# A change to a kernel

A Trainium2 kernel in Tile for eight cores. Each change is traced through the code before it is run; then its result is given, and at the end why.

## The inputs

From the reference program:

~~~python
D_MODEL = 1024
BATCH = 1
SEQ = 512
DEPTH = 1
SSD_EXPAND = 2
D_INNER = SSD_EXPAND * D_MODEL
SSD_HEAD_DIM = 64
SSD_HEADS = D_INNER // SSD_HEAD_DIM
SSD_GROUPS = 8
SSD_STATE = 128
SSD_CONV = 5
SSD_CHUNK = 128
CONV_DIM = D_INNER + 2 * SSD_GROUPS * SSD_STATE
ATTN_HEAD_DIM = 64
ATTN_Q_HEADS = D_MODEL // ATTN_HEAD_DIM
ATTN_KV_HEADS = 4
ATTN_WIDTH = ATTN_Q_HEADS * ATTN_HEAD_DIM
KV_WIDTH = ATTN_KV_HEADS * ATTN_HEAD_DIM
WINDOW = 128
BLOCK = 128
N_BUCKETS = 32
MAX_DISTANCE = 128
D_FF = 4 * D_MODEL
EPS = 1e-6
IN_SPLITS = (D_INNER, CONV_DIM, 2 * SSD_HEADS, ATTN_WIDTH, KV_WIDTH, KV_WIDTH, 2 * D_MODEL)
N_IN = sum(IN_SPLITS)
kernel_name = 'hybrid_ssd_swa_encoder'
_drawn_inputs = setup_float32
def setup_float32(seed: int = 0) -> dict:
    key = jax.random.key(0)
    ks = jax.random.split(key, 24)
    f32 = jnp.float32
    nrm = lambda k, shape, s: jax.random.normal(k, shape, f32) * s
    gain = lambda k, shape: 1.0 + 0.05 * jax.random.normal(k, shape, f32)
    dt0 = jnp.exp(jax.random.uniform(ks[10], (DEPTH, 2, SSD_HEADS), f32, math.log(1e-3), math.log(1e-1)))
    return {
        'x': jax.random.normal(ks[0], (BATCH, SEQ, D_MODEL), f32),
        'pre_mix_norm': gain(ks[1], (DEPTH, D_MODEL)),
        'w_in': nrm(ks[2], (DEPTH, D_MODEL, N_IN), D_MODEL ** -0.5),
        'b_gate': nrm(ks[3], (DEPTH, 2 * D_MODEL), 0.1),
        'conv_w': nrm(ks[4], (DEPTH, SSD_CONV, 1, CONV_DIM), SSD_CONV ** -0.5),
        'conv_b': nrm(ks[5], (DEPTH, CONV_DIM), 0.02),
        'dt_bias': dt0 + jnp.log(-jnp.expm1(-dt0)),
        'a_log': jnp.log(jax.random.uniform(ks[6], (DEPTH, 2, SSD_HEADS), f32, 1.0, 16.0)),
        'd_skip': gain(ks[7], (DEPTH, SSD_HEADS)),
        'ssd_norm': gain(ks[8], (DEPTH, D_INNER)),
        'w_ssd_out': nrm(ks[9], (DEPTH, D_INNER, D_MODEL), D_INNER ** -0.5),
        'attn_sink': nrm(ks[11], (DEPTH, ATTN_Q_HEADS), 0.5),
        'rel_bias_table': nrm(ks[12], (N_BUCKETS, ATTN_Q_HEADS), 0.5),
        'w_attn_out': nrm(ks[13], (DEPTH, ATTN_WIDTH, D_MODEL), ATTN_WIDTH ** -0.5),
        'w_o': nrm(ks[14], (DEPTH, D_MODEL, D_MODEL), D_MODEL ** -0.5),
        'post_mix_norm': gain(ks[15], (DEPTH, D_MODEL)),
        'pre_mlp_norm': gain(ks[16], (DEPTH, D_MODEL)),
        'w_mlp_in': nrm(ks[17], (DEPTH, D_MODEL, D_FF), D_MODEL ** -0.5),
        'w_mlp_out': nrm(ks[18], (DEPTH, D_FF, D_MODEL), D_FF ** -0.5),
        'post_mlp_norm': gain(ks[19], (DEPTH, D_MODEL)),
    }
def setup_float32(seed=0):
    import zlib
    import numpy as np
    out = dict(_drawn_inputs(seed))
    spreads = {}
    factors = {'d_skip': 3.011, 'attn_sink': 8.0, 'conv_b': 2.76}
    for name, (base, spread) in spreads.items():
        noise = np.random.default_rng([zlib.crc32(name.encode()), seed]).standard_normal(out[name].shape)
        drawn = base * np.exp(spread * noise) if base else spread * noise
        out[name] = __import__('jax').numpy.asarray(drawn.astype(out[name].dtype))
    for name, factor in factors.items():
        out[name] = (out[name] * factor).astype(out[name].dtype)
    return out
def setup_inputs():
    return {k: jnp.asarray(v).astype(jnp.bfloat16) for k, v in setup_float32(0).items()}
~~~

## The kernel

This version passes the check below. Lines that stand in the diff are not repeated here, as marked.

~~~python
from concourse import mybir
import concourse.bass as bass
import numpy as np
import ml_dtypes
BF = mybir.dt.bfloat16
F32 = mybir.dt.float32
OP = mybir.AluOpType
AF = mybir.ActivationFunctionType
AX = mybir.AxisListType
ALL = ("core_a", "core_b", "hbm")
NEG = -1e30
EPS = 1e-6
W_X, W_B, W_C, W_DT, W_Q, W_K, W_V, W_G = 2048, 4096, 5120, 6144, 6208, 7232, 7488, 7744
BUCKET_START = [0, 1, 2, 3, 4, 5, 6, 7, 8, 12, 16, 23, 32, 46, 64, 91]
def input_shard_spec():
    return {
        "w_mlp_in": (None, None, ALL),
        "w_mlp_out": (None, ALL, None),
        "ssd_norm": (None, ALL),
        "d_skip": (None, ALL),
        "rel_bias_table": (None, ALL),
        "attn_sink": (None, ALL),
        "dt_bias": (None, None, ALL),
        "a_log": (None, None, ALL),
    }
def _constants():
    i = np.arange(128)
    ident = np.eye(128)
    upper = (i[:, None] <= i[None, :]).astype(np.float64)
    lower = (i[:, None] >= i[None, :]).astype(np.float64)
    mask_f = np.where(i[None, :] >= i[:, None], 0.0, NEG)
    mask_b = np.where(i[None, :] <= i[:, None], 0.0, NEG)
    ones = np.ones((128, 128))
    sel = np.zeros((128, 8, 128))
    for dh in range(8):
        sel[dh, dh, :] = 1.0
        sel[8 + dh, dh, :] = 1.0
    ind = np.zeros((128, 8, 4))
    for hl in range(2):
        for c in range(4):
            for dh in range(8):
                ind[hl * 32 + c * 8 + dh, dh, c] = 1.0
    hot = np.zeros((128, 512))
    for m in range(511):
        rel = m - 255
        n = abs(rel)
        if n > 128:
            hot[32, m] = NEG
        else:
            b = max(k for k in range(16) if BUCKET_START[k] <= n)
            hot[b + (16 if rel > 0 else 0), m] = 1.0
    parts = [ident, upper, lower, mask_f, mask_b, ones, ones / 256.0, ones / 1024.0,
             sel.reshape(128, -1), ind.reshape(128, -1), hot]
    offs, at = [], 0
    for p in parts:
        offs.append((at, at + p.shape[1]))
        at += p.shape[1]
    return np.concatenate(parts, 1).astype(ml_dtypes.bfloat16), offs
def kernel(tc, ins, outs):
    nc = tc.nc
    V, S, G, T = nc.vector, nc.scalar, nc.gpsimd, nc.tensor
    GROUP = [list(range(8))]
    pid = nc.partition_id()
    consts, offs = _constants()
    cdram = nc.inline_tensor(consts, name="consts")
    x = ins["x"][0]
    w_in = ins["w_in"][0].rearrange("(k p) c -> p k c", p=128)
    with tc.sbuf_pool(name="sb", bufs=1) as sb, \
            tc.sbuf_pool(name="wk", bufs=2) as wk, \
            tc.psum_pool(name="pm", bufs=4) as pm, \
            tc.psum_pool(name="pt", bufs=2) as pt, \
            tc.psum_pool(name="pa", bufs=2) as pa, \
            tc.tile_pool(name="dr", bufs=1, space=bass.MemoryType.DRAM) as dr:
        def mm(shape=(128, 512), dt=F32):
            return pm.tile(list(shape), dt, name="mm")
        def tp(shape, dt=BF):
            return pt.tile(list(shape), dt, name="tp")
        def at(shape=(128, 512), dt=F32):
            return pa.tile(list(shape), dt, name="at")
        xh = sb.tile([128, 2, 4, 1024], BF, name="xh", tag="a16")
        xt, hn = xh[:, 0], xh[:, 1]
# ... lines 82 to 88 stand in the diff
        sel = C(8).rearrange("p (d s) -> p d s", d=8)
        ind = C(9).rearrange("p (d c) -> p d c", d=8)
        hot = C(10)
        prow = sb.tile([128, 128], BF, name="prow")
        G.memset(prow[:], 0.0)
        cw = ins["conv_w"][0, :, 0, :]
# ... lines 95 to 112 stand in the diff
        wz = sb.tile([128, 8, 256], BF, name="wz", tag="w4b")
        wg = sb.tile([128, 8, 2, 128], BF, name="wg", tag="w4c")
        wq = sb.tile([128, 8, 128], BF, name="wq")
        wkk = sb.tile([128, 8, 2, 64], BF, name="wkk")
        wvd = sb.tile([128, 8, 72], BF, name="wvd")
# ... lines 118 to 148 stand in the diff
        w1h = [sb.tile([128, 8, 256], BF, name="w1h%d" % i, tag="w4" + "ab"[i]) for i in range(2)]
        w2 = sb.tile([128, 4, 1024], BF, name="w2")
        def bulk(out, name):
            nc.sync.dma_start(out=out, in_=ins[name][0].rearrange("(k p) c -> p k c", p=128))
        bulk(wao[:], "w_attn_out")
        bulk(wso[:], "w_ssd_out")
        bulk(wo[:], "w_o")
        for i in range(2):
            nc.sync.dma_start(out=w1h[i][:], in_=ins["w_mlp_in"][0].rearrange("(k p) c -> p k c", p=128)[:, :, 256 * i:256 * i + 256])
# ... lines 158 to 191 stand in the diff
                V.tensor_scalar(out=dg[:, t, k, :], in0=ident, scalar1=pf[:, 5 * t + k:5 * t + k + 1],
                                scalar2=None, op0=OP.mult)
        bgh = sb.tile([128, 2], F32, name="bgh")
# ... lines 195 to 261 stand in the diff
        V.scalar_tensor_tensor(out=dtv[:], in0=dtr[:], scalar=0.0, in1=dtl[:], op0=OP.max, op1=OP.add)
        ea = sm("ea", F32, (128, 8))
        S.activation(ea[:], small[:, 8:16], AF.Exp)
        av, ah, al = sm("av"), sm("ah", BF), sm("al", BF)
        V.scalar_tensor_tensor(out=av[:], in0=dtv[:], scalar=-1.0, in1=ea[:].unsqueeze(1).broadcast_to([128, 4, 8]), op0=OP.mult, op1=OP.mult)
        V.tensor_copy(ah[:], av[:])
        V.tensor_tensor(out=al[:], in0=av[:], in1=ah[:], op=OP.subtract)
        dtm, lndt = sm("dtm"), sm("lndt")
        V.tensor_scalar(out=dtm[:], in0=dtv[:], scalar1=1e-18, scalar2=None, op0=OP.max)
        S.activation(lndt[:], dtm[:], AF.Ln)
        csp = tp([128, 2, 4, 8], F32)
        for d, tri in ((0, upper), (1, lower)):
            for n, src in enumerate((ah, al)):
                T.matmul(csp[:, 0, :, 4 * d:4 * d + 4], tri, src[:, :, 4 * d:4 * d + 4], start=n == 0, stop=n == 1)
        for n, src in enumerate((ah, al)):
            T.matmul(csp[:, 1], ones1, src[:], start=n == 0, stop=n == 1)
        cs = sm("cs", F32, (128, 2, 4, 8))
        V.tensor_copy(cs[:], csp[:])
        cshl = sm("cshl", BF, (128, 4, 16))
        V.tensor_copy(cshl[:, :, 0:8], cs[:, 0])
        V.tensor_tensor(out=cshl[:, :, 8:16], in0=cs[:, 0], in1=cshl[:, :, 0:8], op=OP.subtract)
        sbias, bhl = sm("sbias"), sm("bhl", BF, (128, 2, 4, 8))
        V.tensor_tensor(out=sbias[:], in0=lndt[:], in1=cs[:, 0], op=OP.subtract)
        V.tensor_copy(bhl[:, 0], sbias[:])
        V.tensor_tensor(out=bhl[:, 1], in0=sbias[:], in1=bhl[:, 0], op=OP.subtract)
        wsum, wexp, dec = sm("wsum"), sm("wexp", BF), sm("dec")
        V.tensor_tensor(out=wsum[:], in0=sbias[:], in1=cs[:, 1], op=OP.add)
        S.activation(wexp[:], wsum[:], AF.Exp)
        S.activation(dec[:], cs[:, 1], AF.Exp)
        crp = tp([16, 4, 128])
        for c in range(4):
            T.transpose(crp[:, c, :], cshl[:, c, :], ident)
        csr = sm("csr", BF, (16, 512))
        V.tensor_copy(csr[:], crp[:].rearrange("p a b -> p (a b)"))
        brp = tp([64, 128])
# ... lines 297 to 302 stand in the diff
            for t in range(3):
                T.transpose(xp[:, t, :], xc[:, t, c * 128:(c + 1) * 128], ident)
            V.tensor_copy(xtok[:, c], xp[:])
        xw = sb.tile([128, 4, 2, 4, 64], BF, name="xw")
        for c in range(4):
            for d in range(2):
                if (d == 0 and c == 3) or (d == 1 and c == 0):
                    continue
                G.tensor_tensor(out=xw[:, c, d], in0=xtok[:, c, 0:2, :].rearrange("p a (b f) -> p (a b) f", b=2),
                                in1=wexp[:, c, 4 * d:4 * d + 4].unsqueeze(2).broadcast_to([128, 4, 64]), op=OP.mult)
        cbp = mm((128, 4, 128))
        for c in range(4):
            T.matmul(cbp[:, c, :], xc[:, 2, c * 128:(c + 1) * 128], xc[:, 3, c * 128:(c + 1) * 128], start=True, stop=True)
        cbs = sb.tile([128, 512], BF, name="cbs")
        S.copy(cbs[:], cbp[:].rearrange("p a b -> p (a b)"))
        hst = sb.tile([128, 2, 4, 256], BF, name="hst")
        for d in range(2):
            order = [0, 1, 2] if d == 0 else [3, 2, 1]
            nxt = 1 if d == 0 else -1
            for n, c in enumerate(order):
                sp = mm((128, 256))
                T.matmul(sp[:], xtok[:, c, 2, :], xw[:, c, d].rearrange("p a b -> p (a b)"), start=True, stop=True)
                if n == 0:
                    V.tensor_copy(hst[:, d, c + nxt, :], sp[:])
                else:
                    tmp = wk.tile([128, 256], F32, name="stmp")
                    V.tensor_tensor(out=tmp[:].rearrange("p (a b) -> p a b", a=4),
# ... lines 330 to 389 stand in the diff
                k0, k1 = max(b - 1, 0), min(b + 1, 3)
                nk = k1 - k0 + 1
                lo = 129 if b == 0 else 0
                wd = nk * 128 + 1
                q0 = 0 if b == 0 else 1
                sp = at((128, 385))
                T.matmul(sp[:, 0:wd], ident, bias[:, a, lo:lo + wd], start=True, stop=False)
                T.matmul(sp[:, q0:q0 + nk * 128], qT[64 * a:64 * a + 64, b * 128:(b + 1) * 128],
                         kT[64 * a:64 * a + 64, k0 * 128:(k1 + 1) * 128], start=False, stop=True)
                nm = wk.tile([128, 1], F32, name="nm")
                V.tensor_reduce(out=nm[:], in_=sp[:, 0:wd], axis=AX.X, op=OP.max, negate=True)
                p = wk.tile([128, 385], BF, name="p")
                den = wk.tile([128, 1], F32, name="den")
                S.activation(p[:, 0:wd], sp[:, 0:wd], AF.Exp, bias=nm[:], accum_out=den[:])
                rv = wk.tile([128, 1], F32, name="rv")
                V.reciprocal(rv[:], den[:])
                pn = wk.tile([128, 384], BF, name="pn")
                V.tensor_scalar(out=pn[:, 0:nk * 128], in0=p[:, q0:q0 + nk * 128], scalar1=rv[:], scalar2=None, op0=OP.mult)
                pp = tp([128, 3, 128])
                for k in range(nk):
                    T.transpose(pp[:, k, :], pn[:, k * 128:(k + 1) * 128], ident)
                pT = wk.tile([128, 3, 128], BF, name="pT")
                V.tensor_copy(pT[:, 0:nk, :], pp[:, 0:nk, :])
                for k in range(nk):
# ... lines 414 to 419 stand in the diff
            with tc.collective(replica_groups=GROUP, shared_outs=[dst], sems=1) as cc:
                (rsem,) = cc.sems
                inc = cc.remote_dma_broadcast_einops(dst, src, remote_sem=rsem, rearrange="R p S f -> S p R f")
                cc.wait_inc(rsem, inc, acquire=[dst])
        def fl(t):
            return t[:].rearrange("p s a f -> p s (a f)")
        a2a(fl(recvA), fl(sendA))
        a2a(fl(recvY), fl(sendY))
        xop = tp([128, 8, 64])
        for k in range(8):
            T.transpose(xop[:, k, :], xo[:, k * 128:(k + 1) * 128], ident[0:64, 0:64])
        xoT = sb.tile([128, 8, 64], BF, name="xoT")
        V.tensor_copy(xoT[:], xop[:])
        pat = mm((128, 8, 64))
        for j in range(8):
            for k in range(8):
                T.matmul(pat[:, j, :], wao[:, k, j * 128:(j + 1) * 128], recvA[:, k, 0, :], start=k == 0, stop=k == 7)
        ga = sb.tile([128, 8, 64], F32, name="ga", tag="f0")
        V.scalar_tensor_tensor(out=ga[:], in0=recvA[:, :, 2, :], scalar=1.0, in1=pat[:], op0=OP.add, op1=OP.mult)
        pss = mm((128, 8, 64))
        for j in range(8):
            for k in range(16):
                T.matmul(pss[:, j, :], wso[:, k, j * 128:(j + 1) * 128], recvY[:, k // 2, k % 2, :], start=k == 0, stop=k == 15)
        gs = sb.tile([128, 8, 64], F32, name="gs", tag="f1")
        V.scalar_tensor_tensor(out=gs[:], in0=recvA[:, :, 1, :], scalar=1.0, in1=pss[:], op0=OP.add, op1=OP.mult)
        mT = sb.tile([128, 8, 64], BF, name="mT")
        V.tensor_tensor(out=mT[:], in0=gs[:], in1=ga[:], op=OP.add)
        pmx = mm((128, 8, 64))
        for j in range(8):
            for k in range(8):
                T.matmul(pmx[:, j, :], wo[:, k, j * 128:(j + 1) * 128], mT[:, k, :], start=k == 0, stop=k == 7)
# ... lines 451 to 457 stand in the diff
                T.matmul(vps[:], ones1024, q[:, j, :], start=j == 0, stop=j == 7)
            l = sb.tile([128, 64], F32, name=name + "l")
            rr = sb.tile([128, 64], F32, name=name + "r")
            S.activation(l[:], vps[:], AF.Ln, bias=eps[:])
            S.activation(rr[:], l[:], AF.Exp, scale=-0.5)
            return rr[:].unsqueeze(1).broadcast_to([128, 8, 64])
        g2h = sb.tile([128, 8], F32, name="g2h")
        V.tensor_scalar(out=g2h[:], in0=pf[:, G2:G2 + 8], scalar1=0.5, scalar2=None, op0=OP.mult)
        r2 = rms(pmx[:], 0.5, "n2")
        t2 = sb.tile([128, 8, 64], F32, name="t2", tag="f0")
        V.tensor_tensor(out=t2[:], in0=pmx[:], in1=g2h[:].unsqueeze(2).broadcast_to([128, 8, 64]), op=OP.mult)
        V.tensor_tensor(out=t2[:], in0=t2[:], in1=r2, op=OP.mult)
        x2 = sb.tile([128, 8, 64], F32, name="x2")
        V.tensor_tensor(out=x2[:], in0=t2[:], in1=xoT[:], op=OP.add)
        r3 = rms(x2[:], 1.0, "n3")
        t3 = sb.tile([128, 8, 64], F32, name="t3", tag="f1")
        V.tensor_tensor(out=t3[:], in0=x2[:], in1=gbc(G3), op=OP.mult)
        h2 = sb.tile([128, 512], BF, name="h2")
        V.tensor_tensor(out=h2[:].rearrange("p (j f) -> p j f", j=8), in0=t3[:], in1=r3, op=OP.mult)
        late = sb.tile([128, 2, 8, 512], BF, name="late", tag="c16")
        hall = late[:, 0]
        with tc.collective(replica_groups=GROUP, shared_outs=[hall], sems=1) as cc:
            (rsem,) = cc.sems
            inc = cc.remote_dma_broadcast_einops(hall, h2[:], remote_sem=rsem, repeat="R p f -> S p R f")
            cc.wait_inc(rsem, inc, acquire=[hall])
        hv = hall.rearrange("p r (j f) -> p r j f", j=8)
        hid = sb.tile([128, 4, 512], BF, name="hid", tag="u4")
        for f in range(4):
            ps = mm((128, 8, 64))
            for k in range(8):
                T.matmul(ps[:], w1h[f // 2][:, k, (f % 2) * 128:(f % 2) * 128 + 128], hv[:, :, k, :], start=k == 0, stop=k == 7)
            rl = wk.tile([128, 512], BF, name="rl")
            S.activation(rl[:], ps[:].rearrange("p a b -> p (a b)"), AF.Relu)
            V.tensor_tensor(out=hid[:, f, :], in0=rl[:], in1=rl[:], op=OP.mult)
        sendF = sb.tile([128, 8, 8, 64], BF, name="sendF", tag="b8")
        for j in range(8):
            ps = mm()
            for f in range(4):
                T.matmul(ps[:], w2[:, f, j * 128:(j + 1) * 128], hid[:, f, :], start=f == 0, stop=f == 3)
            if j % 2 == 0:
                S.copy(sendF[:, :, j, :], ps[:].rearrange("p (s f) -> p s f", s=8))
            else:
                V.tensor_copy(sendF[:, :, j, :], ps[:].rearrange("p (s f) -> p s f", s=8))
        recvF = late[:, 1].rearrange("p r (a b) -> p r a b", a=8)
        a2a(late[:, 1], fl(sendF))
        pf2 = mm()
        for r in range(8):
            T.matmul(pf2[:], ident, recvF[:, r].rearrange("p a b -> p (a b)"), start=r == 0, stop=r == 7)
        pfv = pf2[:].rearrange("p (a b) -> p a b", a=8)
        r4 = rms(pfv, 1.0, "n4")
        t4 = sb.tile([128, 8, 64], F32, name="t4", tag="f0")
        V.tensor_tensor(out=t4[:], in0=pfv, in1=gbc(G4), op=OP.mult)
        V.tensor_tensor(out=t4[:], in0=t4[:], in1=r4, op=OP.mult)
        o = sb.tile([128, 8, 64], BF, name="o")
        V.tensor_tensor(out=o[:], in0=t4[:], in1=x2[:], op=OP.add)
        op_ = tp([128, 4, 128])
        o2 = sb.tile([128, 4, 2, 64], BF, name="o2")
        V.tensor_copy(o2[:], o[:].rearrange("p (b a) f -> p a b f", b=2))
        for a in range(4):
            T.transpose(op_[:, a, :], o2[:, a].rearrange("p b f -> p (b f)"), ident)
        ot = sb.tile([128, 512], BF, name="ot")
        V.tensor_copy(ot[:], op_[:].rearrange("p a b -> p (a b)"))
        oall = sb.tile([128, 8, 512], BF, name="oall", tag="d32")
        with tc.collective(replica_groups=GROUP, shared_outs=[oall[:]], sems=1) as cc:
            (rsem,) = cc.sems
            inc = cc.remote_dma_broadcast_einops(oall[:], ot[:], remote_sem=rsem, repeat="R p f -> S p R f")
            cc.wait_inc(rsem, inc, acquire=[oall[:]])
# ... lines 525 to 527 stand in the diff
~~~

## The check

Each version is built for the chip and then run in the instruction-level simulator with its race detector on. The run must end, and the outputs must be finite and agree with the reference within bounds. A version can fail by a data race, a semaphore race, a deadlock, NaN or inf, wrong values, a read of memory that it has not written, or a refusal by the build. The simulator fills memory that was never written with NaN and refuses most reads of bytes that still belong to an earlier tile. Tile gives a tile its slot at its first write; tiles of one tag take their slots in the order in which the code first writes them, while other ready work may be reordered; a deadlock over slots is found when the kernel is built. The race detector takes semaphore waits and drains, with what follows from them, as order. Queue order serves between TensorE's matmuls and transposes, except in the row-tile case below; on another engine it does not order a compute instruction's write after an earlier compute instruction's read, whatever the distance. It also counts as data races, when nothing orders them, two engines on one PSUM bank and 32-partition quadrant, reads included; two matmuls from different row tiles of one tiling mode into one bank and quadrant; and two Pool instructions in which different Q7 cores both read or both write the same 16 partitions, the cores being counted from each operand's start partition. A wait on an engine's compute instruction covers its earlier compute instructions. Most reads of SBUF or PSUM bytes last written under another tensor's name are refused, padding included.

## Change 1, to the kernel above

~~~diff
--- before.py
+++ after.py
@@ -82,7 +82,7 @@
         for t in range(4):
             nc.sync.dma_start(out=xt[:, t, :], in_=x[t * 128:(t + 1) * 128, :])
         cst = sb.tile([128, consts.shape[1]], BF, name="cst")
-        S.dma_start(out=cst[:], in_=cdram[:])
+        S.dma_start(out=cst[:, 0:128], in_=cdram[:, 0:128])
         def C(n):
             return cst[:, offs[n][0]:offs[n][1]]
         ident, upper, lower, mask_f, mask_b, ones1, ones256, ones1024 = (C(n) for n in range(8))
@@ -95,18 +95,20 @@
         cb = ins["conv_b"][0]
         def rows(ap, k):
             return ap.rearrange("(k p) -> k p", k=k)
-        S.dma_start(out=prow[28:36, :], in_=rows(ins["pre_mix_norm"][0], 8))
+        g1r = sb.tile([8, 128], BF, name="g1r")
+        S.dma_start(out=g1r[:], in_=rows(ins["pre_mix_norm"][0], 8))
+        S.dma_start(out=cst[:, 128:], in_=cdram[:, 128:])
         ch_off = [pid * 256, pid * 256 + 128, pid * 128 + 2048, pid * 128 + 3072]
         for t in range(4):
-            S.dma_start(out=prow[5 * t:5 * t + 5, :], in_=cw[:, bass.ds(ch_off[t], 128)])
-        S.dma_start(out=prow[20:22, :], in_=rows(cb[bass.ds(pid * 256, 256)], 2))
-        S.dma_start(out=prow[22:23, :], in_=rows(cb[bass.ds(pid * 128 + 2048, 128)], 1))
-        S.dma_start(out=prow[23:24, :], in_=rows(cb[bass.ds(pid * 128 + 3072, 128)], 1))
-        S.dma_start(out=prow[24:26, :], in_=rows(ins["ssd_norm"][0], 2))
-        S.dma_start(out=prow[26:28, :], in_=ins["b_gate"][0].rearrange("(h c) -> h c", h=2)[:, bass.ds(pid * 128, 128)])
-        S.dma_start(out=prow[36:44, :], in_=rows(ins["post_mix_norm"][0], 8))
-        S.dma_start(out=prow[44:52, :], in_=rows(ins["pre_mlp_norm"][0], 8))
-        S.dma_start(out=prow[52:60, :], in_=rows(ins["post_mlp_norm"][0], 8))
+            G.dma_start(out=prow[5 * t:5 * t + 5, :], in_=cw[:, bass.ds(ch_off[t], 128)])
+        G.dma_start(out=prow[20:22, :], in_=rows(cb[bass.ds(pid * 256, 256)], 2))
+        G.dma_start(out=prow[22:23, :], in_=rows(cb[bass.ds(pid * 128 + 2048, 128)], 1))
+        G.dma_start(out=prow[23:24, :], in_=rows(cb[bass.ds(pid * 128 + 3072, 128)], 1))
+        G.dma_start(out=prow[24:26, :], in_=rows(ins["ssd_norm"][0], 2))
+        G.dma_start(out=prow[26:28, :], in_=ins["b_gate"][0].rearrange("(h c) -> h c", h=2)[:, bass.ds(pid * 128, 128)])
+        G.dma_start(out=prow[36:44, :], in_=rows(ins["post_mix_norm"][0], 8))
+        G.dma_start(out=prow[44:52, :], in_=rows(ins["pre_mlp_norm"][0], 8))
+        G.dma_start(out=prow[52:60, :], in_=rows(ins["post_mlp_norm"][0], 8))
         wx = sb.tile([128, 8, 256], BF, name="wx", tag="w4a")
         wb = sb.tile([128, 8, 128], BF, name="wb", tag="w2b")
         wc = sb.tile([128, 8, 128], BF, name="wc", tag="w2c")
@@ -118,31 +120,31 @@
         kvh = pid // 2
         def wload(out, col, n):
             nc.sync.dma_start(out=out, in_=w_in[:, :, bass.ds(col, n)])
+        for d in range(2):
+            wload(wvd[:, :, 64 + 4 * d:68 + 4 * d], pid * 4 + (W_DT + 32 * d), 4)
+        wload(wvd[:, :, 0:64], kvh * 64 + W_V, 64)
         wload(wx[:], pid * 256 + W_X, 256)
         wload(wb[:], pid * 128 + W_B, 128)
         wload(wc[:], pid * 128 + W_C, 128)
-        for d in range(2):
-            wload(wvd[:, :, 64 + 4 * d:68 + 4 * d], pid * 4 + (W_DT + 32 * d), 4)
-        wload(wvd[:, :, 0:64], kvh * 64 + W_V, 64)
+        wload(wq[:], pid * 128 + W_Q, 128)
+        wload(wkk[:, :, 0, :], kvh * 64 + W_K, 64)
         wload(wz[:], pid * 256, 256)
         for h in range(2):
             wload(wg[:, :, h, :], pid * 128 + (W_G + 1024 * h), 128)
-        wload(wq[:], pid * 128 + W_Q, 128)
-        wload(wkk[:, :, 0, :], kvh * 64 + W_K, 64)
         small = sb.tile([128, 16], BF, name="small")
-        S.dma_start(out=small[:, 0:8].rearrange("p (d r) -> p d r", d=2), in_=ins["dt_bias"][0].unsqueeze(0).broadcast_to([128, 2, 4]))
-        S.dma_start(out=small[:, 8:16].rearrange("p (d r) -> p d r", d=2), in_=ins["a_log"][0].unsqueeze(0).broadcast_to([128, 2, 4]))
+        G.dma_start(out=small[:, 0:8].rearrange("p (d r) -> p d r", d=2), in_=ins["dt_bias"][0].unsqueeze(0).broadcast_to([128, 2, 4]))
+        G.dma_start(out=small[:, 8:16].rearrange("p (d r) -> p d r", d=2), in_=ins["a_log"][0].unsqueeze(0).broadcast_to([128, 2, 4]))
         dsk = sb.tile([128, 2], BF, name="dsk")
         dsv = ins["d_skip"][0].rearrange("(h j) -> j h", j=2)
         for j in range(2):
-            S.dma_start(out=dsk[64 * j:64 * j + 64, :], in_=dsv[j:j + 1, :].broadcast_to([64, 2]))
+            G.dma_start(out=dsk[64 * j:64 * j + 64, :], in_=dsv[j:j + 1, :].broadcast_to([64, 2]))
         snk = sb.tile([128, 2], BF, name="snk")
-        S.dma_start(out=snk[:], in_=ins["attn_sink"][0:1, :].broadcast_to([128, 2]))
+        G.dma_start(out=snk[:], in_=ins["attn_sink"][0:1, :].broadcast_to([128, 2]))
         tab = sb.tile([64, 2], BF, name="tab")
         G.memset(tab[32:33, :], 1.0)
-        S.dma_start(out=tab[0:32, :], in_=ins["rel_bias_table"][:, :])
+        G.dma_start(out=tab[0:32, :], in_=ins["rel_bias_table"][:, :])
         xo = sb.tile([64, 1024], BF, name="xo")
-        S.dma_start(out=xo[:], in_=x[bass.ds(pid * 64, 64), :])
+        G.dma_start(out=xo[:], in_=x[bass.ds(pid * 64, 64), :])
         wao = sb.tile([128, 8, 1024], BF, name="wao", tag="c16")
         wso = sb.tile([128, 16, 1024], BF, name="wso", tag="d32")
         wo = sb.tile([128, 8, 1024], BF, name="wo", tag="a16")
@@ -158,34 +160,58 @@
         bulk(w2[:], "w_mlp_out")
         eps = sb.tile([128, 1], F32, name="eps")
         V.memset(eps[:], EPS)
+        sched = tc.manual_schedule(engines={mybir.EngineType.Activation})
+        sched.__enter__()
+        S.preload_act_table_set("natural_log_exp_and_others")
+        warm = sb.tile([128, 512], BF, name="warm")
+        V.memset(warm[:], 0.0)
+        wps = at()
+        for i in range(12):
+            T.matmul(wps[:], warm[:, 0:128], warm[:], start=True, stop=True)
         ss = sb.tile([128, 4], F32, name="ss")
         rs = sb.tile([128, 4], F32, name="rs")
         lnv = sb.tile([128, 4], F32, name="lnv")
         hT = sb.tile([128, 8, 512], BF, name="hT", tag="b8")
         hp = [mm((128, 2, 512), BF) for _ in range(4)]
         for t in range(4):
-            junk = wk.tile([128, 1024], BF, name="junk")
-            if t % 2 == 0:
+            for k in range(8):
+                T.transpose(hp[k // 2][:, k % 2, t * 128:(t + 1) * 128], xt[:, t, k * 128:(k + 1) * 128], ident)
+            if t < 2:
+                junk = wk.tile([128, 1024], BF, name="junk")
                 S.activation(junk[:], xt[:, t, :], AF.Square, accum_out=ss[:, t:t + 1])
-            else:
-                V.scalar_tensor_tensor(out=junk[:], in0=xt[:, t, :], scalar=1.0, in1=xt[:, t, :],
-                                       op0=OP.mult, op1=OP.mult, accum_out=ss[:, t:t + 1])
-            S.activation(lnv[:, t:t + 1], ss[:, t:t + 1], AF.Ln, bias=eps[:], scale=1.0 / 1024)
-            S.activation(rs[:, t:t + 1], lnv[:, t:t + 1], AF.Exp, scale=-0.5)
-            V.tensor_scalar(out=hn[:, t, :], in0=xt[:, t, :], scalar1=rs[:, t:t + 1], scalar2=None, op0=OP.mult)
-            for k in range(8):
-                T.transpose(hp[k // 2][:, k % 2, t * 128:(t + 1) * 128], hn[:, t, k * 128:(k + 1) * 128], ident)
+        gps = tp([128, 8])
+        T.transpose(gps[:], g1r[:], ident[0:8, 0:8])
+        g1f = sb.tile([128, 8], F32, name="g1f")
+        V.tensor_copy(g1f[:], gps[:])
         pps = tp([128, 128])
         T.transpose(pps[:], prow[:], ident)
         pf = sb.tile([128, 64], F32, name="pf")
         V.tensor_copy(pf[:], pps[:, 0:64])
         CW, CB_, NW, BG, G1, G2, G3, G4 = 0, 20, 24, 26, 28, 36, 44, 52
         for k in range(8):
-            g = pf[:, G1 + k:G1 + k + 1]
+            g = g1f[:, k:k + 1]
             if k % 2 == 0:
                 S.activation(hT[:, k, :], hp[k // 2][:, k % 2, :], AF.Copy, scale=g)
             else:
                 V.tensor_scalar(out=hT[:, k, :], in0=hp[k // 2][:, k % 2, :], scalar1=g, scalar2=None, op0=OP.mult)
+        for t in range(2, 4):
+            junk = wk.tile([128, 1024], BF, name="junk")
+            if t == 3:
+                S.activation(junk[:], xt[:, t, :], AF.Square, accum_out=ss[:, t:t + 1])
+            else:
+                V.scalar_tensor_tensor(out=junk[:], in0=xt[:, t, :], scalar=1.0, in1=xt[:, t, :],
+                                       op0=OP.mult, op1=OP.mult, accum_out=ss[:, t:t + 1])
+        S.activation(lnv[:], ss[:], AF.Ln, bias=eps[:], scale=1.0 / 1024)
+        S.activation(rs[:], lnv[:], AF.Exp, scale=-0.5)
+        rsh = sb.tile([128, 2, 4], BF, name="rsh")
+        V.tensor_copy(rsh[:, 0], rs[:])
+        V.tensor_tensor(out=rsh[:, 1], in0=rs[:], in1=rsh[:, 0], op=OP.subtract)
+        rbp = at((128, 4, 128))
+        for t in range(4):
+            for n in range(2):
+                T.matmul(rbp[:, t, :], rsh[:, n, t:t + 1].broadcast_to([128, 128]), ident, start=n == 0, stop=n == 1)
+        rbc = sb.tile([128, 512], F32, name="rbc")
+        V.tensor_copy(rbc[:], rbp[:].rearrange("p a b -> p (a b)"))
         dg = sb.tile([128, 4, 5, 128], BF, name="dg")
         for t in range(4):
             for k in range(5):
@@ -195,67 +221,23 @@
         V.tensor_scalar(out=bgh[:], in0=pf[:, BG:BG + 2], scalar1=0.5, scalar2=None, op0=OP.mult)
         dskf = sb.tile([128, 2], F32, name="dskf")
         V.tensor_copy(dskf[:], dsk[:])
-        tabb = sb.tile([64, 2, 128], BF, name="tabb")
-        V.tensor_copy(tabb[0:33], tab[0:33, :].unsqueeze(2).broadcast_to([33, 2, 128]))
-        scr = dr.tile([2, 128, 512], BF, name="scr")
-        vec = sb.tile([128, 2, 512], BF, name="vec", tag="v2")
-        bias = sb.tile([128, 2, 386], BF, name="bias")
-        for a in range(2):
-            bps = at()
-            T.matmul(bps[:], tabb[0:33, a, :], hot[0:33, :], start=True, stop=True)
-            S.copy(vec[:, a, :], bps[:])
-            S.dma_start(out=scr[a], in_=vec[:, a, :])
-            flat = scr[a].flatten()
-            S.dma_start(out=bias[:, a, 1:385],
-                        in_=flat[127:127 + 128 * 511].rearrange("(p f) -> p f", f=511)[:, 0:384])
-            V.tensor_copy(bias[:, a, 0:1], snk[:, a:a + 1])
-            V.tensor_copy(bias[:, a, 385:386], snk[:, a:a + 1])
         def proj(lhs):
             ps = mm()
             for k in range(8):
                 T.matmul(ps[:], lhs(k), hT[:, k, :], start=k == 0, stop=k == 7)
             return ps
-        ucv = sb.tile([128, 4, 516], BF, name="ucv", tag="u4")
-        G.memset(ucv[:], 0.0)
-        xc = sb.tile([128, 4, 512], BF, name="xc")
-        conv_lhs = [lambda k: wx[:, k, 0:128], lambda k: wx[:, k, 128:256], lambda k: wb[:, k, :], lambda k: wc[:, k, :]]
-        for t in range(4):
-            ps = proj(conv_lhs[t])
-            if t % 2 == 0:
-                S.copy(ucv[:, t, 2:514], ps[:])
-            else:
-                V.tensor_copy(ucv[:, t, 2:514], ps[:])
         vps = mm((128, 4, 128))
         for t in range(4):
             for k in range(8):
                 T.matmul(vps[:, t, 0:72], hT[:, k, t * 128:(t + 1) * 128], wvd[:, k, :], start=k == 0, stop=k == 7)
-        for t in range(4):
-            cps = mm()
-            for k in range(5):
-                T.matmul(cps[:], dg[:, t, k, :], ucv[:, t, k:k + 512], start=k == 0, stop=k == 4)
-            S.activation(xc[:, t, :], cps[:], AF.Silu, bias=pf[:, CB_ + t:CB_ + t + 1])
-        zs = sb.tile([128, 2, 512], BF, name="zs")
-        for t in range(2):
-            ps = proj(lambda k: wz[:, k, t * 128:(t + 1) * 128])
-            S.activation(zs[:, t, :], ps[:], AF.Silu)
-        sendA = sb.tile([128, 8, 3, 64], BF, name="sendA")
-        for t in range(2):
-            ps = proj(lambda k: wg[:, k, t, :])
-            S.activation(sendA[:, :, 1 + t, :], ps[:].rearrange("p (s f) -> p s f", s=8), AF.Tanh,
-                         bias=bgh[:, t:t + 1], scale=0.5)
+        vd = sb.tile([128, 4, 72], F32, name="vd")
+        V.tensor_tensor(out=vd[:], in0=vps[:, :, 0:72], in1=rs[:].unsqueeze(2).broadcast_to([128, 4, 72]), op=OP.mult)
         vt = sb.tile([128, 4, 64], BF, name="vt")
-        V.tensor_copy(vt[:], vps[:, :, 0:64])
-        V.tensor_copy(wkk[:, :, 1, :], wkk[:, :, 0, :])
-        qT = sb.tile([128, 512], BF, name="qT")
-        kT = sb.tile([128, 512], BF, name="kT")
-        ps = proj(lambda k: wq[:, k, :])
-        S.activation(qT[:], ps[:], AF.Copy, scale=0.125)
-        ps = proj(lambda k: wkk[:, k, :, :].rearrange("p a b -> p (a b)"))
-        V.tensor_copy(kT[:], ps[:])
+        V.tensor_copy(vt[:], vd[:, :, 0:64])
         def sm(name, dt=F32, shape=(128, 4, 8)):
             return sb.tile(list(shape), dt, name=name)
         dtr, dta, dte, dtl, dtv = sm("dtr"), sm("dta"), sm("dte"), sm("dtl"), sm("dtv")
-        V.tensor_tensor(out=dtr[:], in0=vps[:, :, 64:72], in1=small[:, 0:8].unsqueeze(1).broadcast_to([128, 4, 8]), op=OP.add)
+        V.tensor_tensor(out=dtr[:], in0=vd[:, :, 64:72], in1=small[:, 0:8].unsqueeze(1).broadcast_to([128, 4, 8]), op=OP.add)
         V.scalar_tensor_tensor(out=dta[:], in0=dtr[:], scalar=-1.0, in1=dtr[:], op0=OP.mult, op1=OP.min)
         S.activation(dte[:], dta[:], AF.Exp)
         S.activation(dtl[:], dte[:], AF.Ln, bias=1.0)
@@ -297,6 +279,61 @@
         T.transpose(brp[:], bhl[:].rearrange("p a b c -> p (a b c)"), ident)
         biasr = sm("biasr", BF, (64, 128))
         V.tensor_copy(biasr[:], brp[:])
+        Es = sb.tile([128, 8, 512], BF, name="Es")
+        ecs = sb.tile([128, 8, 384], BF, name="ecs")
+        for r in range(4):
+            for d in range(2):
+                dh = 4 * d + r
+                lo = 128 if d == 0 else 0
+                ep = at((128, 384))
+                T.matmul(ep[:], sel[0:16, dh, :], csr[:, lo:lo + 384], start=True, stop=True)
+                S.activation(ecs[:, dh, :], ep[:], AF.Exp)
+                dp = at()
+                T.matmul(dp[:], sel[0:16, dh, :], csr[:], start=True, stop=False)
+                T.matmul(dp[:].rearrange("p (c l) -> p c l", c=4), biasr[:],
+                         ind[0:64, dh, :].unsqueeze(2).broadcast_to([64, 4, 128]), start=False, stop=True)
+                S.activation(Es[:, dh, :], dp[:], AF.Exp)
+                ev = Es[:, dh, :].rearrange("p (c l) -> p c l", c=4)
+                sg = 1 if d == 0 else -1
+                G.affine_select(out=ev, in_=ev, compare_op=OP.is_ge, fill=0.0, base=0,
+                                pattern=[[0, 4], [sg, 128]], channel_multiplier=-sg)
+            G.tensor_tensor(out=Es[:, r, :], in0=Es[:, r, :], in1=Es[:, 4 + r, :], op=OP.add)
+        ucv = sb.tile([128, 4, 516], BF, name="ucv", tag="u4")
+        G.memset(ucv[:], 0.0)
+        xc = sb.tile([128, 4, 512], BF, name="xc")
+        conv_lhs = [lambda k: wx[:, k, 0:128], lambda k: wx[:, k, 128:256], lambda k: wb[:, k, :], lambda k: wc[:, k, :]]
+        for t in range(4):
+            ps = proj(conv_lhs[t])
+            V.tensor_tensor(out=ucv[:, t, 2:514], in0=ps[:], in1=rbc[:], op=OP.mult)
+        for t in (2, 3, 0, 1):
+            cps = mm()
+            for k in range(5):
+                T.matmul(cps[:], dg[:, t, k, :], ucv[:, t, k:k + 512], start=k == 0, stop=k == 4)
+            S.activation(xc[:, t, :], cps[:], AF.Silu, bias=pf[:, CB_ + t:CB_ + t + 1])
+        V.tensor_copy(wkk[:, :, 1, :], wkk[:, :, 0, :])
+        qT = sb.tile([128, 512], BF, name="qT")
+        kT = sb.tile([128, 512], BF, name="kT")
+        ps = proj(lambda k: wq[:, k, :])
+        V.scalar_tensor_tensor(out=qT[:], in0=ps[:], scalar=0.125, in1=rbc[:], op0=OP.mult, op1=OP.mult)
+        ps = proj(lambda k: wkk[:, k, :, :].rearrange("p a b -> p (a b)"))
+        V.tensor_tensor(out=kT[:], in0=ps[:], in1=rbc[:], op=OP.mult)
+        S.preload_act_table_set("natural_log_exp_and_others")
+        tabb = sb.tile([64, 2, 128], BF, name="tabb")
+        V.tensor_copy(tabb[0:33], tab[0:33, :].unsqueeze(2).broadcast_to([33, 2, 128]))
+        scr = dr.tile([2, 128, 512], BF, name="scr")
+        vec = sb.tile([128, 2, 512], BF, name="vec", tag="v2")
+        bias = sb.tile([128, 2, 386], BF, name="bias")
+        for a in range(2):
+            bps = at()
+            T.matmul(bps[:], tabb[0:33, a, :], hot[0:33, :], start=True, stop=True)
+            V.tensor_copy(vec[:, a, :], bps[:])
+            nc.sync.dma_start(out=scr[a], in_=vec[:, a, :])
+            flat = scr[a].flatten()
+            nc.sync.dma_start(out=bias[:, a, 1:385],
+                        in_=flat[127:127 + 128 * 511].rearrange("(p f) -> p f", f=511)[:, 0:384])
+            V.tensor_copy(bias[:, a, 0:1], snk[:, a:a + 1])
+            V.tensor_copy(bias[:, a, 385:386], snk[:, a:a + 1])
+        sendA = sb.tile([128, 8, 3, 64], BF, name="sendA")
         xtok = sb.tile([128, 4, 3, 128], BF, name="xtok")
         for c in range(4):
             xp = tp([128, 3, 128])
@@ -330,60 +367,13 @@
                                     in0=hst[:, d, c, :].rearrange("p (a b) -> p a b", a=4),
                                     in1=dec[:, c, 4 * d:4 * d + 4].unsqueeze(2).broadcast_to([128, 4, 64]), op=OP.mult)
                     V.tensor_tensor(out=hst[:, d, c + nxt, :], in0=sp[:], in1=tmp[:], op=OP.add)
-        cwt = sb.tile([128, 8, 384], BF, name="cwt")
-        Ms = sb.tile([128, 4, 512], BF, name="Ms")
         for r in range(4):
-            Es = []
             for d in range(2):
                 dh = 4 * d + r
                 lo = 128 if d == 0 else 0
-                ep = at((128, 384))
-                T.matmul(ep[:], sel[0:16, dh, :], csr[:, lo:lo + 384], start=True, stop=True)
-                ec = wk.tile([128, 384], BF, name="ec")
-                S.activation(ec[:], ep[:], AF.Exp)
-                V.tensor_tensor(out=cwt[:, dh, :], in0=xc[:, 3, lo:lo + 384], in1=ec[:], op=OP.mult)
-                dp = at()
-                T.matmul(dp[:], sel[0:16, dh, :], csr[:], start=True, stop=False)
-                T.matmul(dp[:].rearrange("p (c l) -> p c l", c=4), biasr[:],
-                         ind[0:64, dh, :].unsqueeze(2).broadcast_to([64, 4, 128]), start=False, stop=False)
-                T.matmul(dp[:].rearrange("p (c l) -> p c l", c=4), ident,
-                         (mask_f if d == 0 else mask_b).unsqueeze(1).broadcast_to([128, 4, 128]), start=False, stop=True)
-                E = wk.tile([128, 512], BF, name=f"E{d}")
-                S.activation(E[:], dp[:], AF.Exp)
-                Es.append(E)
-            es = wk.tile([128, 512], BF, name="es")
-            G.tensor_tensor(out=es[:], in0=Es[0][:], in1=Es[1][:], op=OP.add)
-            V.tensor_tensor(out=Ms[:, r, :], in0=es[:], in1=cbs[:], op=OP.mult)
-        u2 = sb.tile([128, 2, 512], BF, name="u2", tag="v2")
-        sq = sb.tile([128, 2, 512], BF, name="sq")
-        for q in range(2):
-            yp = mm()
-            for c in range(4):
-                for j in range(2):
-                    r = 2 * q + j
-                    terms = [(xtok[:, c, q, 64 * j:64 * j + 64], Ms[:, r, c * 128:(c + 1) * 128])]
-                    if c > 0:
-                        terms.append((hst[:, 0, c, 64 * r:64 * r + 64], cwt[:, r, (c - 1) * 128:c * 128]))
-                    if c < 3:
-                        terms.append((hst[:, 1, c, 64 * r:64 * r + 64], cwt[:, 4 + r, c * 128:(c + 1) * 128]))
-                    for n, (l, rr) in enumerate(terms):
-                        T.matmul(yp[64 * j:64 * j + 64, c * 128:(c + 1) * 128], l, rr, start=n == 0, stop=n == len(terms) - 1)
-            u = wk.tile([128, 512], BF, name="u")
-            V.scalar_tensor_tensor(out=u[:], in0=xc[:, q, :], scalar=dskf[:, q:q + 1], in1=yp[:], op0=OP.mult, op1=OP.add)
-            V.tensor_tensor(out=u2[:, q, :], in0=u[:], in1=zs[:, q, :], op=OP.mult)
-            S.activation(sq[:, q, :], u2[:, q, :], AF.Square)
-        vp = mm()
-        for q in range(2):
-            T.matmul(vp[:], ones256, sq[:, q, :], start=q == 0, stop=q == 1)
-        yl = sb.tile([128, 512], F32, name="yl")
-        yr = sb.tile([128, 512], BF, name="yr")
-        S.activation(yl[:], vp[:], AF.Ln, bias=eps[:])
-        S.activation(yr[:], yl[:], AF.Exp, scale=-0.5)
-        sendY = sb.tile([128, 8, 2, 64], BF, name="sendY", tag="w2c")
-        for q in range(2):
-            V.scalar_tensor_tensor(out=sendY[:, :, q, :], in0=u2[:, q, :].rearrange("p (s f) -> p s f", s=8),
-                                   scalar=pf[:, NW + q:NW + q + 1], in1=yr[:].rearrange("p (s f) -> p s f", s=8),
-                                   op0=OP.mult, op1=OP.mult)
+                V.tensor_tensor(out=ecs[:, dh, :], in0=xc[:, 3, lo:lo + 384], in1=ecs[:, dh, :], op=OP.mult)
+            V.tensor_tensor(out=Es[:, r, :], in0=Es[:, r, :], in1=cbs[:], op=OP.mult)
+        cwt, Ms = ecs, Es
         aps = mm()
         for b in range(4):
             for a in range(2):
@@ -414,6 +404,47 @@
                     T.matmul(aps[64 * a:64 * a + 64, b * 128:(b + 1) * 128], vt[:, k0 + k, :], pT[:, k, :],
                              start=k == 0, stop=k == nk - 1)
         S.copy(sendA[:, :, 0, :], aps[:].rearrange("p (s f) -> p s f", s=8))
+        zr = sb.tile([128, 4, 512], BF, name="zr")
+        for t in range(4):
+            ps = proj((lambda k: wz[:, k, t * 128:(t + 1) * 128]) if t < 2 else (lambda k: wg[:, k, t - 2, :]))
+            V.tensor_tensor(out=zr[:, t, :], in0=ps[:], in1=rbc[:], op=OP.mult)
+        zs = sb.tile([128, 2, 512], BF, name="zs")
+        for t in range(2):
+            S.activation(zs[:, t, :], zr[:, t, :], AF.Silu)
+        for t in range(2):
+            S.activation(sendA[:, :, 1 + t, :], zr[:, 2 + t, :].rearrange("p (s f) -> p s f", s=8), AF.Tanh,
+                         bias=bgh[:, t:t + 1], scale=0.5)
+        S.preload_act_table_set("natural_log_exp_and_others")
+        u2 = sb.tile([128, 2, 512], BF, name="u2", tag="v2")
+        sq = sb.tile([128, 2, 512], BF, name="sq")
+        for q in range(2):
+            yp = mm()
+            for c in range(4):
+                for j in range(2):
+                    r = 2 * q + j
+                    terms = [(xtok[:, c, q, 64 * j:64 * j + 64], Ms[:, r, c * 128:(c + 1) * 128])]
+                    if c > 0:
+                        terms.append((hst[:, 0, c, 64 * r:64 * r + 64], cwt[:, r, (c - 1) * 128:c * 128]))
+                    if c < 3:
+                        terms.append((hst[:, 1, c, 64 * r:64 * r + 64], cwt[:, 4 + r, c * 128:(c + 1) * 128]))
+                    for n, (l, rr) in enumerate(terms):
+                        T.matmul(yp[64 * j:64 * j + 64, c * 128:(c + 1) * 128], l, rr, start=n == 0, stop=n == len(terms) - 1)
+            u = wk.tile([128, 512], BF, name="u")
+            V.scalar_tensor_tensor(out=u[:], in0=xc[:, q, :], scalar=dskf[:, q:q + 1], in1=yp[:], op0=OP.mult, op1=OP.add)
+            V.tensor_tensor(out=u2[:, q, :], in0=u[:], in1=zs[:, q, :], op=OP.mult)
+            S.activation(sq[:, q, :], u2[:, q, :], AF.Square)
+        vp = mm()
+        for q in range(2):
+            T.matmul(vp[:], ones256, sq[:, q, :], start=q == 0, stop=q == 1)
+        yl = sb.tile([128, 512], F32, name="yl", tag="f1")
+        yr = sb.tile([128, 512], BF, name="yr")
+        S.activation(yl[:], vp[:], AF.Ln, bias=eps[:])
+        S.activation(yr[:], yl[:], AF.Exp, scale=-0.5)
+        sendY = sb.tile([128, 8, 2, 64], BF, name="sendY", tag="w2c")
+        for q in range(2):
+            V.scalar_tensor_tensor(out=sendY[:, :, q, :], in0=u2[:, q, :].rearrange("p (s f) -> p s f", s=8),
+                                   scalar=pf[:, NW + q:NW + q + 1], in1=yr[:].rearrange("p (s f) -> p s f", s=8),
+                                   op0=OP.mult, op1=OP.mult)
         recvA = sb.tile([128, 8, 3, 64], BF, name="recvA")
         recvY = sb.tile([128, 8, 2, 64], BF, name="recvY", tag="w2b")
         def a2a(dst, src):
@@ -451,7 +482,7 @@
         def gbc(off):
             return pf[:, off:off + 8].unsqueeze(2).broadcast_to([128, 8, 64])
         def rms(src, scale, name):
-            q = sb.tile([128, 8, 64], BF, name=name + "q")
+            q = sb.tile([128, 8, 64], BF, name=name + "q", tag="nq")
             S.activation(q[:], src, AF.Square, scale=scale)
             vps = tp([128, 64], F32)
             for j in range(8):
@@ -525,3 +556,4 @@
         dst = outs[0][0].rearrange("(r t) (b f) -> b t r f", t=64, b=2)
         nc.sync.dma_start(out=dst[0], in_=oall[0:64])
         S.dma_start(out=dst[1], in_=oall[64:128])
+        sched.__exit__(None, None, None)
~~~

### Trace

1. The hunks in diff order, without judgement.
- `cst` arrives in two Activation-queue DMAs, columns 0:128 and 128:.
- `g1r` [8,128] replaces `prow[28:36]`. The other `prow` rows, `small`, `dsk`, `snk`, `tab` and `xo` move to Pool DMAs.
- Weight loads on sync are reordered.
- `manual_schedule` covers Activation. Table preloads and 12 warm-up matmuls into `wps` (pool `at`) are added.
- `hp` now holds transposed raw `xt`. `rs` is applied later through `rbc` and `vd`.
- The gain comes from `gps`/`g1f`.
- The bias table, conv, q/k and z/gate blocks move, and `scr`/`bias` DMAs go to sync.
- `Es` [128,8,512] and `ecs` [128,8,384] replace `E0`, `E1`, `es`, `ec`, `cwt` and `Ms`. The mask matmul becomes a Pool `affine_select`.
- The SSD output block moves after attention. `yl` takes tag `f1`, and the `rms` squares take tag `nq`.
- The schedule is exited at the end.

2. Constants and gains: does anything read unwritten bytes? The two halves of `cst` cover all its columns. `G.memset(prow[:], 0.0)` remains, so `prow[28:36]` is zero, and its former reader `pf[:, G1+k]` is replaced by `g1f[:, k:k+1]`. `T.transpose(gps[:], g1r[:], ident[0:8, 0:8])` maps [8,128] to [128,8] under a fully written `g1r`. G2 to G4 still come from `pf`. The Pool DMAs target SBUF only, with no transpose, which the Trainium skill's DMA page allows on that queue. Closed.

3. Normalisation: does the deferred factor reach every projection? `hT[:, k]` is g·xᵀ. For token block t, `rbp[:, t, :]` is the sum over k of rsh[k,n,t]·ident[k,f], which is rs[f] on all 128 rows, high part then low part. `rbc` therefore holds rs along the free axis.
- Conv inputs multiply by `rbc` before the convolution, and the pad columns 0:2 and 514:516 stay zero.
- q carries 0.125 and `rbc`; k carries `rbc`.
- z and gates pass through `zr`.
- `vps` has tokens on partitions, so `rs[:].unsqueeze(2)` is the right axis in `vd`.

All four `ss` columns are written before `S.activation(lnv[:], ss[:], ...)`: columns 0, 1 and 3 by Activation, column 2 by Vector. The values agree.

4. PSUM pools: `mm` 4 + `tp` 2 + `at` 2 = 8 banks. The four `hp` tiles occupy `mm`, and their readers write `hT` before `vps` needs a slot. `wps` is written 12 times by TensorE and released; `rbp` takes the other `at` slot, then `ep` and `dp` alternate. The `hp` halves read by Activation (k even) and Vector (k odd) share banks, but Tile tracks same-bank pairs. `vps[:, :, 0:72]` reads only written columns.

5. Can the fixed Activation order close a cycle? In outline, up to `yr`, the printed order is Square 0 and 1, even-k `hT`, Square 3, Ln/Exp, dt work, `Es`/`ecs` Exps, conv Silus, `cbs` copy, attention Exps, `aps` copy, z Silu/Tanh, `sq` Squares, `yl`/`yr`. Every producer stands earlier: conv Silu needs `rbc` and `dg`; attention needs `bias`; z needs `hT` and `wz`. `aps` keeps one `mm` slot through attention, leaving three for the z projections. No earlier Activation instruction waits for a slot that only a later one frees.

6. Sync loads: `w1h[1]` takes tag `w4b` after `wz`, whose last reader now follows attention, while attention needs the `scr`/`bias` DMAs on the same queue. Is that a cycle? Only if sync keeps source order. The manual schedule names only `mybir.EngineType.Activation`, so ready `scr` DMAs may be placed ahead of a load with no slot. Not a forced deadlock.

7. Tags and space. `yl` is last read by the Exp for `yr`, before `gs` takes `f1`. Each `nq` tile is consumed by its `vps` matmuls before the next one. Additions are about 22 KiB (`Es` 8, `ecs` 6, `zr` 4, `rbc` 2, `vd`, `warm` and small tiles). Removals are about 21.5 KiB (`cwt` 6, `Ms` 4, doubled `E0`/`E1` 4, `ec` 1.5, `es` 2, `yl` 2, two squares 2). Growth is small.

8. Is the `affine_select` polarity right? For d = 0, `pattern=[[0, 4], [1, 128]]` with `channel_multiplier=-1` keeps l − p ≥ 0, which is `mask_f`. For d = 1 the signs flip to p − l ≥ 0, which is `mask_b`. Selection positions are correct. The G add of `Es[4+r]` follows on the same partitions.

9. What does the Exp see before that selection? The old code added the mask with `(mask_f if d == 0 else mask_b)` in PSUM, so forbidden entries were near −1e30 and Exp gave 0. Now `S.activation(Es[:, dh, :], dp[:], AF.Exp)` runs on cs[l] − cs[s] + ln dt[s] for all pairs. For d = 0, cs falls with position because a = −dt·exp(a_log). At l = 0, s = 127 the exponent is the positive sum of 127 terms dt·A, plus ln dt.

10. Size of that sum: exp(a_log) is uniform on 1..16, and dt0 is log-uniform on 1e-3..1e-1. The dt projection has unit spread, because `w_in` has scale 1024^-0.5 and the row is normalised, so mean dt is roughly 1.5·dt0. With dt0 = 0.08 and A = 12, the sum is near 127·0.12·12 = 183, less about 2 for ln dt. fp32 and bf16 overflow near 88.7, so dt0·A of about 0.45 or more suffices. That is roughly an eighth of the 64 direction-head pairs, so several heads cross the limit. `factors` does not touch dt or A.

11. Does anything clip the value first? No min or clamp stands between `dp` and the Exp. The Trainium skill's ScalarE page gives +Inf for a +Inf input and a high-saturation piece for large inputs; it does not state that piece's value for exp. The mathematical result, e^180, has no finite bf16. So `Es` receives inf in forbidden entries.

12. Does the select cure it? `fill=0.0` replaces exactly those entries before the G add, so a true selection leaves final `Es` and the outputs finite. The inf still exists in a written tile and is read by `affine_select`. A check on intermediates stops at that Exp; a check on outputs alone does not.

13. Remaining places: in `ecs` the exponents are at most 0. `cwt` and `Ms` are aliases of tiles rescaled in place by Vector after `xc` and `cbs`. `sendA` parts 0, 1 and 2 are all written before `a2a`. The moved yp block reads unchanged operands. No second fault appears.

14. Weighing: the rest of the rewrite agrees algebraically and in its orderings. The one certain event is the overflow of the unmasked Exp into `Es` on several heads, on every schedule. It is harmless to the result if only outputs are judged, and fatal if inf on the way counts. The forecast is inf at `S.activation(Es[:, dh, :], dp[:], AF.Exp)`, with a pass as the main alternative through the zero fill.

Verdict before the run: it produces NaN or inf (chance of passing: 42 in 100).

### Result

The version produced NaN or inf.

~~~text
concourse.bass_interp.WorkerFailure: Worker process crashed during simulation: 1 (exit code 1), 2 (exit code 1), 3 (exit code 1), 5 (exit code 1), 6 (exit code 1), 8 (exit code 1)
Worker 1 raised bass_rust.NonfiniteError: dt.float32@at_443_set:[[512, 128], [1, 512]]_acted has 2870 nonfinite elements, 4.3792724609375%
(The other workers' errors are in this exception's `raised`, and on stderr.)
~~~

## Trying a fix

Steps 9 to 11 found it. Worker 1's 2870 nonfinite elements are 4.379 % of the 128 × 512 in `at_443`, and `dp` is the only `at` tile of that width given to Exp. The exponent needs a bound before Exp; clamping `dp` keeps the Pool mask.

~~~diff
--- before.py
+++ after.py
@@ -293,4 +293,5 @@
                 T.matmul(dp[:].rearrange("p (c l) -> p c l", c=4), biasr[:],
                          ind[0:64, dh, :].unsqueeze(2).broadcast_to([64, 4, 128]), start=False, stop=True)
+                V.tensor_scalar(out=dp[:], in0=dp[:], scalar1=60.0, scalar2=None, op0=OP.min)
                 S.activation(Es[:, dh, :], dp[:], AF.Exp)
                 ev = Es[:, dh, :].rearrange("p (c l) -> p c l", c=4)
~~~

Exp now sees at most 60, about 1.1e26, finite in fp32 and bf16; `affine_select` still zeroes those entries. Allowed entries have cs[l] - cs[s] at most about 0 plus ln dt, far below 60, so they keep their values. Vector writes fp32 in PSUM between TensorE and Activation, an order that Tile tracks; no space is added. The remaining risk is a race or value fault that the crash hid. Chance of passing: 88 in 100.

The patched version passed the check.

The pass confirms that bounding `dp` before the Exp removes the inf; the patched version was not run on a chip. The patch cures the fault and keeps the Pool selection. It gives up a direct step from TensorE to Activation: each of the eight `dp` tiles now passes through Vector first. The clamp could instead write to an SBUF tile that the Exp reads, which no run tested.

## Why change 1 failed

The deciding rule comes from the message: the simulator rejects a nonfinite activation result, even one that a later instruction overwrites, so the zero fill comes too late. Before the change the `mask_f`/`mask_b` matmul protected this Exp: it made the forbidden exponents about −1e30.

On a chip only the checker objects: the code replaces exactly those entries by zero before the add, though no chip run shows it.

The trace in hindsight. The forecast was right, and by the true cause: step 9 found the unmasked Exp, and step 12 saw that the select comes after it. One number is false. Step 10, "dt0·A of about 0.45 or more suffices": 127 · 1.5 · 0.45 is 85.7, under 88.7, and ln dt lowers it further, so about 0.48 is needed; the eighth of the pairs still holds roughly (about 0.12). The result settles step 12's doubt: activation results are checked, not outputs alone. Step 6 rested on the rule that other ready work may be reordered; the version was built and simulated, and the patched version passed, so no slot deadlock exists there. Of the steps that decide, 8, 9 and 12 hold.

To carry over. When a change moves a causal mask from before an Exp to a select after it, work out the exponent over the excluded entries from the inputs' real ranges; where it can overflow, bound it or keep a mask before the Exp, because this simulator rejects an inf in an activation result even if a later instruction overwrites it.
